# A change to a kernel

A Trainium2 kernel in raw Bass. Each change is traced through the code before it is run; then its result is given, and at the end why.

## The inputs

From the reference program:

~~~python
D_MODEL = 1024
BATCH = 1
SEQ = 1024
DEPTH = 1
GRID_W = 64
MEM_TOKENS = 256
MLSTM_HEADS = 4
MLSTM_QK_DIM = 64
MLSTM_V_DIM = 128
MLSTM_CHUNK = 64
MLSTM_CONV = 5
NA_HEADS = 8
NA_HEAD_DIM = 32
NA_WIN_ROWS = 8
NA_WIN_COLS = 16
MEM_HEADS = 4
MEM_HEAD_DIM = 64
N_BRANCH = 3
D_FF = 4 * D_MODEL
EPS = 1e-6
MLSTM_QK_W = MLSTM_HEADS * MLSTM_QK_DIM
MLSTM_V_W = MLSTM_HEADS * MLSTM_V_DIM
NA_W = NA_HEADS * NA_HEAD_DIM
MEM_W = MEM_HEADS * MEM_HEAD_DIM
IN_SPLITS = (2 * MLSTM_QK_W, MLSTM_V_W, MLSTM_V_W, 2 * MLSTM_HEADS, 2 * MLSTM_HEADS,
             3 * NA_W, MEM_W, N_BRANCH * D_MODEL)
D_IN = sum(IN_SPLITS)
A_DK = 128
A_DV = 128
A_HEADS = D_MODEL // (2 * A_DV)
CONV_K = 4
B_DK = 128
B_DV = 128
B_HEADS = D_MODEL // (2 * B_DV)
ROPE_BASE = 10000.0
CHUNK = 64
N_GROUPS = 8
EXPERTS_PER_GROUP = 8
N_EXPERTS = N_GROUPS * EXPERTS_PER_GROUP
TOP_K = 2
D_EXPERT = 256
A_QK = A_HEADS * A_DK
A_V = A_HEADS * A_DV
A_CONV = 2 * A_QK + A_V
B_QK = B_HEADS * B_DK
def setup_inputs(seed=0):
    out = dict(first_inputs(seed))
    for name, value in second_inputs(seed + 1).items():
        if name != "x":
            out[name + "_2"] = value
    return out
def setup_inputs(seed=0):
    import zlib
    import numpy as np
    out = dict(_drawn_inputs(seed))
    spreads = {}
    factors = {'conv_b': 4.02,
     'b_igate': 8.0,
     'g_na_q': 4.163,
     'g_na_k': 4.412,
     'rpb': 4.382,
     'g_mem': 4.277,
     'g_mem_q': 4.787,
     'g_mem_k': 6.107,
     'attn_norm_2': 3.197,
     'norm_a_2': 6.521,
     'norm_b_2': 8.0,
     'ffn_norm_2': 4.17,
     'final_norm_2': 2.868}
    for name, (base, spread) in spreads.items():
        noise = np.random.default_rng([zlib.crc32(name.encode()), seed]).standard_normal(out[name].shape)
        drawn = base * np.exp(spread * noise) if base else spread * noise
        out[name] = jnp.asarray(drawn.astype(out[name].dtype))
    for name, factor in factors.items():
        out[name] = (out[name] * factor).astype(out[name].dtype)
    return out
~~~

## The kernel

This version passes the check below. Parts that the changes do not touch are left out, as marked.

~~~python
import math
from contextlib import ExitStack
import numpy as np
import concourse.bass as bass
from concourse import mybir
ALU = mybir.AluOpType
ACT = mybir.ActivationFunctionType
AX = mybir.AxisListType
F32 = mybir.dt.float32
I32 = mybir.dt.int32
U32 = mybir.dt.uint32
F32R = mybir.dt.float32r
P = 128
BANK = 512
D = 1024
S = 1024
KT = D // P
TT = S // P
MEM = 256
EPS = 1e-6
D_FF = 4096
M_HEADS, M_QK, M_V, M_CONV = 4, 64, 128, 5
NA_HEADS, NA_HD, GRID_W, WIN_R, WIN_C = 8, 32, 64, 8, 16
# ... lines 24 to 31 left out
        self.sem = ctx.enter_context(nc.semaphore(name))
# ... lines 33 to 42 left out
class Chip:
    def __init__(self, nc, ctx, io):
        self.nc, self.io, self.ctx = nc, io, ctx
        self.psum = ctx.enter_context(nc.psum_tensor("banks", [P, 8, BANK], F32))
        self.raw = ctx.enter_context(nc.sbuf_tensor("raw_weights", [P, KT, HALF], F32))
# ... lines 48 to 56 left out
    def bank(self, i, n=BANK, parts=P):
        return self.psum[0:parts, i, 0:n]
    def sb(self, mem, name, shape, dt=F32):
        return mem.enter_context(self.nc.sbuf_tensor(name, shape, dt))
# ... lines 61 to 65 left out
    def sem(self, mem, name):
        return mem.enter_context(self.nc.semaphore(name))
    def load_chunks(self, sp, upto):
        while self.loaded < min(upto, len(self.chunks)):
            j = self.loaded
            src, kt, n = self.chunks[j]
# ... lines 72 to 98 left out
def split(dve, vector, steps, whole, upper, lower):
    steps.then_wait(dve, take_upper(vector, upper, whole))
# ... lines 101 to 103 left out
C_QK, C_V, C_O, C_NAQK, C_NAV, C_MEMKV = range(0, 12, 2)
# ... lines 105 to 134 left out
def load_const(c, eng, name, shape, landed):
    eng.dma_start(c.k[name][tuple(slice(None) for _ in shape)], c.io["k_" + name]).then_inc(landed, 16)
# ... lines 137 to 145 left out
        def _(sp):
            load(sp, sizes[0::2])
        @block.scalar
        def _(act):
            load(act, sizes[1::2])
            act.wait_ge(c.consts_landed, 16 * c.n_consts)
# ... lines 152 to 173 left out
        block = mem.enter_context(nc.Block())
        @block.sync
        def _(sp):
            for i in range(n):
                if i >= XS:
                    sp.wait_ge(normed, i - XS + 1)
                sp.dma_start(xs[:, i % XS, :], tiles[i][0]).then_inc(landed[i % XS], 16)
                if i == XS - 1:
                    for const, shape in others:
                        load_const(c, sp, const, shape, others_landed)
                if i == XS:
                    c.load_chunks(sp, 1)
            c.load_chunks(sp, 2)
            sp.wait_ge(others_landed, 16 * len(others))
# ... lines 188 to 208 left out
        def _(pl):
            pool.then_wait(pl, nc.gpsimd.memset(half[:, :], -0.5))
            for i in range(n):
                pl.wait_ge(squared, i + 1)
                pool.then_wait(pl, nc.gpsimd.tensor_scalar(ms[:, i:i + 1], ss[:, i:i + 1], 1.0 / D, EPS, ALU.mult, ALU.add))
                nc.gpsimd.tensor_tensor(rstd[:, i:i + 1], ms[:, i:i + 1], half[:, :], ALU.pow).then_inc(rstd_ready, 1)
# ... lines 215 to 241 left out
        def _(pe):
            pe.wait_ge(needed_landed, 16 * len(needed))
            for i in range(n):
                pe.wait_ge(normed, i + 1)
                for g in range(2):
                    b = 2 * i + g
                    if b >= NB:
                        pe.wait_ge(copied, b - NB + 1)
                    for k in range(4):
                        last = nc.tensor.transpose(c.bank(b % NB)[:, k * P:(k + 1) * P],
                                                   xn[:, i % XN, (4 * g + k) * P:(4 * g + k + 1) * P], c.k["ident"][:, :])
                    last.then_inc(transposed, 1)
class TileNorm:
# ... lines 255 to 268 left out
    def row(self, i):
        return self.xn[:, i % self.SLOTS, :]
    def turned(self, i, g):
        return self.c.bank((2 * i + g) % 4).rearrange("p (a b) -> p a b", a=4)
    def square(self, act, i, x):
        if i >= self.SLOTS:
            act.wait_ge(self.transposed, 2 * (i - self.SLOTS + 1))
        self.c.nc.scalar.activation(self.row(i), x, ACT.Square, accum_out=self.ss[:, i:i + 1]).then_inc(self.squared, 1)
# ... lines 277 to 286 left out
    def scale(self, dve, i, x):
# ... lines 288 to 290 left out
        self.c.nc.vector.scalar_tensor_tensor(self.row(i), x, self.rstd[:, i:i + 1], self.gain, ALU.mult, ALU.mult).then_inc(self.normed, 1)
# ... lines 292 to 317 left out
        last = pe.matmul(out, acts[:, k, m * P:(m + 1) * P], w[:, k, :], start=(k == 0), stop=(k == kt - 1))
# ... lines 319 to 321 left out
        last = pe.matmul(out, w[:, k, c0:c0 + P], acts[:, k, t0:t0 + nt], start=(k == 0), stop=(k == kt - 1))
    return last
PASSES = ((0, 0), (0, 1), (1, 0))
def split_tokens(pe, bank, acts, pair, w, kt=KT):
# ... lines 326 to 338 left out
def split_channels(pe, out, acts, t0, nt, w, c0, kt=KT):
    for k in range(kt):
        for x, y in PASSES:
            last = pe.matmul(out, w[x][:, k, c0:c0 + P].bitcast(F32R), acts[y][:, k, t0:t0 + nt].bitcast(F32R),
# ... lines 343 to 349 stand in the diff
        whole_back = c.sem(mem, "in1_whole_back")
        product = c.sem(mem, "in1_product")
        copied = c.sem(mem, "in1_copied")
        rows_taken = c.sem(mem, "in1_rows_taken")
        padded = c.sem(mem, "in1_padded")
        conv_done = c.sem(mem, "in1_conv_done")
        silu_done = c.sem(mem, "in1_silu_done")
# ... lines 357 to 362 stand in the diff
        block = mem.enter_context(nc.Block())
        I, X, T1, DCUM, A, M, W, WS = range(8)
        @block.sync
        def _(sp):
            c.load_chunks(sp, C_NAQK + 2)
        @block.tensor
        def _(pe):
            for th in range(2):
                for k in range(KT):
                    for x, y in PASSES:
                        last = nc.tensor.matmul(c.psum[0:WIDTH, th, :], w_if[x][:, k, :].bitcast(F32R),
# ... lines 374 to 376 left out
            for i in range(8):
# ... lines 378 to 382 left out
                split_channels(nc.tensor, c.bank((i + 2) % 8), hT, i % 2 * BANK, BANK, c.parts(j), i // 2 % 2 * P).then_inc(product, 1)
# ... lines 384 to 395 left out
        def _(act):
            for i in range(24):
                g = i + 2
                if i == 4:
                    act.wait_ge(x_ready, 1)
                    s_act.then_wait(act, nc.scalar.activation(row(T1), row(T1), ACT.Exp, scale=-1.0))
# ... lines 402 to 409 stand in the diff
                        nc.scalar.activation(qkT[:, ch, :], qkT[:, ch, :], ACT.Silu, bias=c.k["conv1_b"][:, ch:ch + 1]).then_inc(silu_done, 1)
                act.wait_ge(product, g + 1)
                if i in (3, 7, 15, 23):
                    act.sem_inc(c.used, 1)
                b = c.bank(g % 8 if i < 8 else i % 8)
                if i < 8:
                    dst = qk_raw[:, i // 2, PAD + (i % 2) * BANK:PAD + (i % 2 + 1) * BANK]
                elif i < 16:
                    dst, b = v_sb[:, i - 8, :, 0:M_V], b.rearrange("p (h v) -> p h v", h=M_HEADS)
                else:
                    dst = og[:, i - 16, :]
                nc.scalar.activation(dst, b, ACT.Sigmoid if i >= 16 else ACT.Copy).then_inc(copied, 1)
        @block.vector
        def _(dve):
# ... lines 424 to 427 left out
            for th in range(2):
# ... lines 429 to 431 left out
                nc.vector.tensor_copy(row(X)[:, cols], c.psum[32:40, th, :]).then_inc(rows_taken, 1)
            dve.wait_ge(rows_taken, 2)
            s_dve.then_wait(dve, nc.vector.tensor_scalar(row(X), row(X), c.k["b_if"][:, 1:2], None, ALU.add))
            nc.vector.scalar_tensor_tensor(row(T1), row(X), -1.0, row(X), ALU.mult, ALU.max).then_inc(x_ready, 1)
            c.split_chunk(dve, C_V)
            dve.wait_ge(logf_ready, 1)
            s_dve.then_wait(dve, nc.vector.scalar_tensor_tensor(row(X), row(X), 0.0, row(T1), ALU.min, ALU.subtract))
            s_dve.then_wait(dve, nc.vector.tensor_tensor_scan(row(DCUM), c.k["ones"][0:8, 0:1].to_broadcast([8, S]), row(X), 0.0, ALU.mult, ALU.add))
            s_dve.then_wait(dve, nc.vector.scalar_tensor_tensor(row(DCUM), row(X), c.k["dir8"][:, 1:2], row(DCUM), ALU.mult, ALU.add))
            s_dve.then_wait(dve, nc.vector.scalar_tensor_tensor(row(A), row(DCUM), c.k["dir8"][:, 0:1], row(I), ALU.mult, ALU.add))
# ... lines 442 to 444 left out
            s_dve.then_wait(dve, nc.vector.tensor_scalar(row(T1), row(T1), c.k["dir8"][:, 2:3], None, ALU.mult))
            s_dve.then_wait(dve, nc.vector.scalar_tensor_tensor(row(M), row(X), c.k["dir8"][:, 3:4], row(T1), ALU.mult, ALU.add))
# ... lines 447 to 449 left out
            s_dve.then_wait(dve, nc.vector.tensor_scalar(m_end[:, :], by_chunk(M)[:, :, P - 1], forth, None, ALU.mult))
            s_dve.then_wait(dve, nc.vector.scalar_tensor_tensor(m_end[:, :], by_chunk(M)[:, :, 0], back, m_end[:, :], ALU.mult, ALU.add))
            s_dve.done(nc.vector.tensor_scalar(m_ref[:, 1:TT], m_end[:, 0:TT - 1], forth, None, ALU.mult))
            s_dve.then_wait(dve, nc.vector.tensor_scalar(m_ref[:, 0:1], row(M)[:, 0:1], forth, None, ALU.mult))
            s_dve.done(nc.vector.scalar_tensor_tensor(m_ref[:, 0:TT - 1], m_end[:, 1:TT], back, m_ref[:, 0:TT - 1], ALU.mult, ALU.add))
            s_dve.then_wait(dve, nc.vector.scalar_tensor_tensor(m_ref[:, TT - 1:TT], row(M)[:, S - 1:S], back, m_ref[:, TT - 1:TT],
# ... lines 456 to 460 left out
            nc.vector.tensor_tensor(dec_row, m_ref[:, :], m_end[:, :], ALU.subtract).then_inc(m_ready, 1)
            c.split_chunk(dve, C_V + 1)
            dve.wait_ge(copied, 8)
            for ch in range(4):
                if ch == 2:
                    c.split_chunk(dve, C_O)
                for i in range(M_CONV):
                    src = qk_raw[:, ch, i:i + S]
                    if i == 0:
                        ins = nc.vector.tensor_scalar(qkT[:, ch, :], src, c.k["conv1"][:, ch, 0:1], None, ALU.mult)
                    else:
                        ins = nc.vector.scalar_tensor_tensor(qkT[:, ch, :], src, c.k["conv1"][:, ch, i:i + 1],
                                                             qkT[:, ch, :], ALU.mult, ALU.add)
# ... lines 474 to 477 left out
            for m in range(TT):
                dve.wait_ge(product, 18 + m + 1)
                cols = slice(m * P, (m + 1) * P)
                nc.vector.tensor_tensor(whole[:, :, cols], hT[0][:, :, cols], hT[1][:, :, cols], ALU.add).then_inc(whole_back, 1)
# ... lines 482 to 488 stand in the diff
    N = 2 * TT
    DONE = TT
    with ExitStack() as mem:
        r_den = c.sb(mem, "ml_den", [P, 2, 4])
        half = c.sb(mem, "ml_half", [P, M_HEADS])
        at = 0
        def part(*shape):
            nonlocal at
            n = math.prod(shape)
            at += n
            names = " ".join("abcd"[:len(shape)])
            return work[:, at - n:at].rearrange(f"p ({names}) -> p {names}", **dict(zip("abcd", shape)))
        state = part(2, 2, V1)
        junk = part(M_V)
        cols = part(3, TT, 8)
        dec = part(2, 2, TT)
        ss, ms, rstd = (part(TT, M_HEADS) for _ in range(3))
        weights = part(4, M_HEADS, P)
# ... lines 507 to 512 stand in the diff
        s_pool = Steps(nc, mem, "ml_pool_steps")
        s_act = Steps(nc, mem, "ml_act_steps")
        cols_there = c.sem(mem, "ml_cols_there")
# ... lines 516 to 527 stand in the diff
        state_ready = c.sem(mem, "ml_state_ready")
        r_ready = c.sem(mem, "ml_r_ready")
        first_taken = c.sem(mem, "ml_first_direction_taken")
        second_taken = c.sem(mem, "ml_second_direction_taken")
# ... lines 532 to 535 left out
        block = mem.enter_context(nc.Block())
        I, X, T1, DCUM, A, M, W, WS = range(8)
        def unit(n):
            return n % 2, n // 2 if n % 2 == 0 else TT - 1 - n // 2
        def chunk(j):
            return slice(j * P, (j + 1) * P)
        def heads_of(i):
            return [(2 * i + b, b, slice(b * M_QK, (b + 1) * M_QK)) for b in range(2)]
# ... lines 544 to 546 left out
            return c.bank(out_bank(n) + h % 2)[:, h // 2 * V1:h // 2 * V1 + M_V]
        def h_of(t, h):
            return hs[:, t // 2, t % 2, h * M_V:(h + 1) * M_V]
        def place(h):
# ... lines 551 to 575 stand in the diff
                    pe.wait_ge(weighted, n)
                for i in range(2):
                    for h, b, rows_of in heads_of(i):
                        last = nc.tensor.matmul(SCORES[:, b, i * P:(i + 1) * P], qkT[rows_of, 2 + i, chunk(j)],
                                                qkT[rows_of, i, chunk(j)], start=True, stop=True)
# ... lines 581 to 588 left out
            def turn_h(m):
                t = unit(m)[1]
                pe.wait_ge(gated, m - DONE + 1)
                for h in range(M_HEADS):
                    last = nc.tensor.transpose(c.bank(m - DONE)[:, h * P:(h + 1) * P], h_of(t, h), c.k["ident"][:, :])
                last.then_inc(hT_there, 1)
            for which, r in ((0, A), (1, T1), (2, WS)):
                for m in range(TT):
                    nc.tensor.transpose(c.bank(4)[:, which * 64 + m * 8:which * 64 + m * 8 + 8], row(r)[:, chunk(m)], c.k["ident"][0:8, 0:8])
            for d in range(2):
                for i in range(2):
                    for h, b, half_rows in heads_of(i):
# ... lines 601 to 618 stand in the diff
                    pe.wait_ge(cols_ready, 2)
                elif n == 1:
                    pe.wait_ge(k_ready, 4)
                elif n < DONE + 2:
# ... lines 623 to 625 left out
                if n < N - 2:
# ... lines 627 to 631 left out
                if n >= 2:
                    pe.wait_ge(q_ready, n - 1)
                    pe.wait_ge(state_ready, n - 1)
                pe.wait_ge(weighted, n + 1)
                for i in range(2):
                    for h, b, rows_of in heads_of(i):
                        if n >= 2:
                            nc.tensor.matmul(c.bank(out_bank(n) + b)[:, i * V1:(i + 1) * V1], q_scaled[rows_of, n % 2, i, :],
                                             state[rows_of, d, i, :], start=True, stop=False)
                    for h, b, _ in heads_of(i):
# ... lines 642 to 649 stand in the diff
                turn_h(m)
        @block.scalar
        def _(act):
# ... lines 653 to 663 stand in the diff
                act.wait_ge(hT_there, m - DONE + 1)
                nc.scalar.activation(qkT[:, :, chunk(unit(m)[1])], c.bank(m - DONE).rearrange("p (a n) -> p a n", a=4), ACT.Copy)
            exps(0)
            exps(1)
            for n in range(N):
                t = unit(n)[1]
                if n + 2 < N:
# ... lines 671 to 688 left out
        def _(pl):
            s_pool.then_wait(pl, nc.gpsimd.memset(half[:, :], -0.5))
            def select(n):
                d, _ = unit(n)
                pl.wait_ge(exp_done, n + 1)
                sign = 1 if d == 0 else -1
                nc.gpsimd.affine_select(out=weights[:, n % 4, :, :], in_=weights[:, n % 4, :, :], compare_op=ALU.is_ge, fill=0.0,
                                        base=0, pattern=[[0, M_HEADS], [sign, P]], channel_multiplier=-sign).then_inc(masked, 1)
            def weigh_k(n):
# ... lines 698 to 703 left out
                nc.gpsimd.tensor_tensor(k_weighted[:, n % 4, :, :], k_rows[:, j, :].rearrange("p (h e) -> p h e", h=M_HEADS),
                                        ws_col[:, j, 4 * d:4 * d + 4].unsqueeze(2).to_broadcast([P, M_HEADS, M_QK]), ALU.mult).then_inc(kw_ready, 1)
# ... lines 706 to 718 left out
        def _(dve):
            dve.wait_ge(cols_there, 1)
# ... lines 721 to 726 left out
            def weigh(n):
                dve.wait_ge(scores_there, n + 1)
                dve.wait_ge(masked, n + 1)
                w = weights[:, n % 4, :, :].rearrange("p (b i) t -> p b (i t)", b=2)
# ... lines 731 to 740 stand in the diff
                dve.wait_ge(out_there, n + 1)
                for i in range(2):
                    new = c.bank(out_bank(n) + i)[:, 2 * V1:3 * V1]
                    old = state[:, d, i, :]
# ... lines 745 to 752 left out
            def finish(n):
# ... lines 754 to 765 left out
                dve.wait_ge(first_taken, N - n)
# ... lines 767 to 794 left out
def attention_inputs(c, whole, hT, memT, naT, v_na, qmT, kmT, v_mem):
# ... lines 796 to 803 left out
    with ExitStack() as mem:
# ... lines 805 to 822 left out
        block = mem.enter_context(nc.Block())
        @block.sync
        def _(sp):
            c.load_chunks(sp, C_BRANCH + 1)
# ... lines 827 to 865 left out
        def _(act):
            for i, (j, m, w, *_) in enumerate(units):
# ... lines 868 to 873 left out
                part = b[:, 0:w] if j != C_NAV else b[:, 256:512]
# ... lines 875 to 881 left out
                nc.scalar.activation(sq[:, i % NS, 0:w], part, ACT.Square).then_inc(taken, 1)
        @block.gpsimd
        def _(pl):
            pool.then_wait(pl, nc.gpsimd.memset(half[:, :], -0.5))
            for i, (_, _, w, hd, *_) in enumerate(units):
                g = w // hd
                pl.wait_ge(summed, i + 1)
                pool.then_wait(pl, nc.gpsimd.tensor_scalar(ms[:, i, 0:g], ss[:, i, 0:g], 1.0 / hd, EPS, ALU.mult, ALU.add))
                nc.gpsimd.tensor_tensor(rstd[:, i, 0:g], ms[:, i, 0:g], half[:, :].to_broadcast([P, g]), ALU.pow).then_inc(rstd_ready, 1)
        @block.vector
        def _(dve):
# ... lines 893 to 900 left out
            for m in range(TT):
                cols = slice(m * P, (m + 1) * P)
                split(dve, nc.vector, V, whole[:, :, cols], hT[0][:, :, cols], hT[1][:, :, cols]).then_inc(h_split, 1)
# ... lines 904 to 929 left out
def bias_at(t):
    first, second = (window_row(r) - r + WIN_R - 1 for r in (2 * t, 2 * t + 1))
    return NA_EDGE if first == second else first * GRID_W
def attention(c, naT, v_na, qmT, kmT, v_mem, hnT, hcT, tables):
# ... lines 934 to 942 left out
    for kind, _, hp in units:
# ... lines 944 to 946 left out
    with ExitStack() as mem:
# ... lines 948 to 959 left out
        exp_done = c.sem(mem, "at_exp_done")
# ... lines 961 to 966 left out
        block = mem.enter_context(nc.Block())
        def place(head):
            return head % len(tables)
# ... lines 970 to 974 left out
        def _(sp):
            sp.dma_start(v_odd[0:64, :, :], v_na[64:P, 0:TT - 1, :]).then_inc(odd_there, 16)
            sp.dma_start(v_odd[64:P, :, :], v_na[0:64, 1:TT, :]).then_inc(odd_there, 16)
            for head in range(NA_HEADS):
                if head >= len(tables):
                    earlier = head - len(tables)
                    last = units.index(("na", TT - 1, earlier // 2))
                    sp.wait_ge(biased, 2 * na_before(last) + earlier % 2 + 1)
                sp.dma_start(tables[place(head)], c.io["na_bias"][head]).then_inc(bias_there[place(head)], 16)
        @block.tensor
        def _(pe):
            def score(u):
                kind, t, hp = units[u]
# ... lines 988 to 1016 left out
            def values(u):
                kind, t, hp = units[u]
# ... lines 1019 to 1032 left out
                else:
                    if u == units.index(("na", 0, 1)):
                        pe.wait_ge(odd_there, 32)
                    for e in range(2):
                        row = window_row(2 * t + e)
# ... lines 1038 to 1057 left out
        def _(dve):
            def maximum(u):
                kind, t, hp = units[u]
# ... lines 1061 to 1085 left out
            def take(u):
                kind, t, hp = units[u]
# ... lines 1088 to 1101 left out
        def _(act):
            def exps(u):
                kind = units[u][0]
# ... lines 1105 to 1107 left out
                for j in range(2):
                    w = MEM if kind == "mem" else WINDOW
                    p = sc[:, u % NS, j, 0:w]
                    src = c.bank(2 * (u % 2) + j, MEM) if kind == "mem" else p
# ... lines 1112 to 1132 left out
        block = mem.enter_context(nc.Block())
        @block.tensor
        def _(pe):
            for i, (src, dst, m, w) in enumerate(units):
                if i >= NB:
                    pe.wait_ge(copied, i - NB + 1)
                for k in range(w // P):
                    last = nc.tensor.transpose(c.bank(i % NB)[:, k * P:(k + 1) * P], src[:, m, k * P:(k + 1) * P], c.k["ident"][:, :])
                last.then_inc(turned, 1)
        @block.vector
        def _(dve):
            for i, (src, dst, m, w) in enumerate(units):
                dve.wait_ge(turned, i + 1)
                to = dst[:, 0:w // P, m * P:(m + 1) * P]
                b = c.bank(i % NB)[:, 0:w].rearrange("p (a b) -> p a b", b=P)
                if upper is None:
                    nc.vector.tensor_copy(to, b).then_inc(copied, 1)
                else:
                    up = upper[i // TT][:, 0:w // P, m * P:(m + 1) * P]
                    take_upper(nc.vector, up, b).then_inc(upper_taken, 1)
                    dve.wait_ge(upper_taken, i + 1)
                    take_lower(nc.vector, to, b, up).then_inc(copied, 1)
# ... lines 1155 to 1168 left out
        block = mem.enter_context(nc.Block())
        @block.sync
        def _(sp):
            for i in range(12):
                n, b = i // 3, i % 3
                w = branches[b][1]
                if i >= 2:
                    sp.wait_ge(multiplied, 4 * (i - 1))
                sp.dma_start(pw[:, i % 2, 0:w.shape[0] // P, :],
                             w[:, n * HALF:(n + 1) * HALF].rearrange("(k p) n -> p k n", p=P)).then_inc(pw_there[i % 2], 16)
                c.load_chunks(sp, C_BRANCH + i + 2)
            c.load_chunks(sp, C_OUT + 2)
        @block.tensor
        def _(pe):
            for i, (n, b, ch, th) in enumerate(parts):
                q = i // 4
                if i % 4 == 0:
                    c.wait_split(pe, C_BRANCH + q)
                    pe.wait_ge(pw_there[q % 2], 16 * (q // 2 + 1))
                if i >= NB:
                    pe.wait_ge(multiplied, i - NB + 1)
                split_channels(nc.tensor, c.bank(i % NB), hT, th * BANK, BANK, c.parts(C_BRANCH + q), ch * P).then_inc(gate_there, 1)
                acts, w = branches[b]
                mm_channels(nc.tensor, c.bank(NB + i % NB), acts, th * BANK, BANK, pw[:, q % 2, :, :], ch * P,
                            kt=w.shape[0] // P).then_inc(proj_there, 1)
        @block.scalar
        def _(act):
            for i in range(len(parts)):
                act.wait_ge(gate_there, i + 1)
                if i % 4 == 3:
                    act.sem_inc(c.used, 1)
                if i >= 3:
                    act.wait_ge(multiplied, i - 2)
                nc.scalar.activation(gate[:, i % 3, :], c.bank(i % NB), ACT.Sigmoid).then_inc(gate_done, 1)
# ... lines 1203 to 1220 left out
def project_norm(c, name, acts, j0, x_sb, residual, gain, whole=None, hT=None, keep=None, logits=None):
# ... lines 1222 to 1240 left out
        block = mem.enter_context(nc.Block())
        @block.sync
        def _(sp):
            sp.dma_start(x_sb[:, :, :], residual.rearrange("(t p) n -> p t n", p=P)).then_inc(x_there, 16)
            sp.dma_start(gain_row[:, :], gain).then_inc(norm.gain_there, 16)
            if logits is not None:
                sp.dma_start(w_router[:, :, :], c.io["k_w_router"]).then_inc(router_there, 16)
            c.load_chunks(sp, j0 + 5)
            if keep is not None:
                for i in range(TT):
                    sp.wait_ge(kept, i + 1)
                    sp.dma_start(keep[i * P:(i + 1) * P, :], kt[:, i % 2, :]).then_inc(kept_stored[i % 2], 16)
                for i in range(2):
                    sp.wait_ge(kept_stored[i], 16 * (TT // 2))
# ... lines 1255 to 1315 left out
        def _(pl):
            norm.roots(pl)
# ... lines 1318 to 1365 left out
        block = mem.enter_context(nc.Block())
# ... lines 1367 to 1369 left out
        def _(sp):
            c.load_chunks(sp, C_IN2 + 1)
            sp.wait_ge(c.used, C_FFN + 8 * QUARTERS - 1)
            sp.dma_start(norm.gain, gain).then_inc(norm.gain_there, 16)
            c.load_chunks(sp, C_IN2 + 2)
            for m in range(TT):
                sp.wait_ge(added, LAST + m + 1)
                sp.dma_start(x_rows[m * P:(m + 1) * P, :], x_sb[:, m, :]).then_inc(x_stored, 16)
            sp.wait_ge(x_stored, 16 * TT)
# ... lines 1379 to 1431 left out
        def _(pl):
            norm.roots(pl)
# ... lines 1434 to 1469 left out
def delta_inputs(c, hT, qkv, gate, small, ss, conv):
# ... lines 1471 to 1473 left out
    with ExitStack() as mem:
# ... lines 1475 to 1489 left out
        block = mem.enter_context(nc.Block())
        NB = 4
        @block.sync
        def _(sp):
            c.load_chunks(sp, C_IN2 + 9)
# ... lines 1495 to 1583 left out
        def _(dve):
# ... lines 1585 to 1593 left out
            for ch in range(NCH):
# ... lines 1595 to 1600 left out
                for i in range(A_CONV_K):
                    src = raw[:, ch % 2, i:i + S].rearrange("p (a b) -> p a b", a=2)
# ... lines 1603 to 1627 left out
LEVELS = 6
# ... lines 1629 to 1632 left out
def delta_rule(c, qkv, o, small, ss, scratch, ring):
    nc = c.nc
    H, C = A_HEADS, TT
    with ExitStack() as mem:
# ... lines 1637 to 1642 left out
        M = ring[:, 0:LEVELS * 256].rearrange("p (l n) -> p l n", l=LEVELS)
        AT, F_0, F_1 = (ring[:, 1536 + i * BANK:1536 + (i + 1) * BANK] for i in range(3))
        T, U, X = (ring[:, 3072 + i * 256:3072 + (i + 1) * 256] for i in range(3))
# ... lines 1646 to 1658 left out
        A = Steps(nc, mem, "dr_act_steps")
# ... lines 1660 to 1665 left out
        block = mem.enter_context(nc.Block())
# ... lines 1667 to 1995 left out
def retention_inputs(c, hT, q, k, v, gate, tables):
    nc = c.nc
    cos, sin = tables
    with ExitStack() as mem:
# ... lines 2000 to 2005 left out
        block = mem.enter_context(nc.Block())
        FIRST = C_IN2 + 8
        @block.sync
        def _(sp):
            sp.dma_start(cos[:, :, :], c.io["t_cos"]).then_inc(tables_there, 16)
            sp.dma_start(sin[:, :, :], c.io["t_sin"]).then_inc(tables_there, 16)
            c.load_chunks(sp, C_OUT2 + 1)
        @block.tensor
        def _(pe):
            for n in range(4):
                for r in range(2):
                    j = FIRST + 2 * n + r
                    c.wait_split(pe, j)
                    for m in range(TT):
                        if n and r == 0:
                            pe.wait_ge(taken, TT * (n - 1) + m + 1)
                        last = split_rows(nc.tensor, c.bank(m), hT, m, c.wide_parts(j), r)
                        if r:
                            last.then_inc(product, 1)
                    if r == 0:
                        last.then_inc(c.used, 1)
        @block.vector
        def _(dve):
            def heads_of(ap):
                return ap.rearrange("p (h d) -> p h d", h=4)
            dve.wait_ge(tables_there, 32)
            for n in range(4):
                c.split_chunk(dve, FIRST + 2 * n + 1)
                for m in range(TT):
# ... lines 2035 to 2038 left out
                    else:
# ... lines 2040 to 2044 left out
                        else:
                            dst, part = (q, k)[n][:, m, :], tmp[:, i % 2, :]
# ... lines 2047 to 2063 left out
        def _(act):
            for m in range(TT):
                i = 3 * TT + m
                act.wait_ge(product, i + 1)
                if m == TT - 1:
                    act.sem_inc(c.used, 1)
                nc.scalar.activation(gate[:, m, :], c.bank(m), ACT.Silu).then_inc(taken, 1)
# ... lines 2071 to 2088 left out
        block = mem.enter_context(nc.Block())
        @block.sync
        def _(sp):
            sp.dma_start(decay[:, :, :], c.io["t_decay"]).then_inc(s["decay"], 16)
# ... lines 2093 to 2138 left out
        def _(act):
            for m in range(C):
                if m:
                    act.wait_ge(s["o_there"], m)
                for i, dst in enumerate((kT, qdT)):
                    act.wait_ge(s["turned"], 2 * m + i + 1)
                    nc.scalar.activation(dst, c.bank(i), ACT.Copy).then_inc(s["turned_copied"], 1)
                act.wait_ge(s["o_there"], m + 1)
                for h in range(H):
                    if 4 * m + h:
                        act.wait_ge(s["o_squared"], 4 * m + h)
                    nc.scalar.activation(junk, head(c.bank(4 + m % 2), h), ACT.Square, accum_out=oss[:, m, h:h + 1]).then_inc(s["o_squared"], 1)
# ... lines 2151 to 2181 left out
    units, at = [], 0
# ... lines 2183 to 2194 left out
class Experts:
# ... lines 2196 to 2210 left out
    def load_gate_up(self, sp, slot, expert):
        io = self.c.io
        for dst, w in ((self.gate, "w_gate_2"), (self.up, "w_up_2")):
            src = io[w][bass.ds(expert, 1), :, :].rearrange("e (p k) n -> p (e k) n", k=KT)
            sp.dma_start(dst[slot], src).then_inc(self.first_landed[slot], 16)
    def load_down(self, eng, slot, expert):
        src = self.c.io["w_down_2"][bass.ds(expert, 1), :, :].rearrange("e (k p) n -> p (e k) n", p=P)
        eng.dma_start(self.down[slot], src).then_inc(self.down_landed[slot], 16)
def route(c, lg, experts, weights, of_token, to_pick):
    nc = c.nc
    with ExitStack() as mem:
        def t(name, *shape, dt=F32):
            return c.sb(mem, "ro_" + name, [P, *shape], dt)
        E, NG, PG = N_EXPERTS, N_GROUPS, PER_GROUP
# ... lines 2225 to 2231 left out
        M = t("M", TT, E)
        earlier = t("earlier", TT + 1, E)
# ... lines 2234 to 2238 left out
        row = t("row", 4 * E + 1)
# ... lines 2240 to 2264 left out
        block = mem.enter_context(nc.Block())
        @block.sync
        def _(sp):
            sp.wait_ge(order_ready, 1)
            for i in range(EARLY):
                expert = experts.number(sp, slice(i, i + 1))
                experts.load_gate_up(sp, i, expert)
                experts.load_down(sp, i, expert)
        @block.gpsimd
        def _(pl):
            nc.gpsimd.memset(experts.xg[:, :, :], 0.0).then_inc(cleared, 1)
            pl.wait_ge(cleared, 1)
# ... lines 2277 to 2298 left out
        def _(act):
            act.wait_ge(gdiff_ready, 1)
            nc.scalar.activation(gdiff[:, :, :], gdiff[:, :, :], ACT.Exp).then_inc(exps_ready, 1)
            act.wait_ge(e21_ready, 1)
            nc.scalar.activation(e21[:, :, :], e21[:, :, :], ACT.Exp).then_inc(exps_ready, 1)
# ... lines 2304 to 2418 left out
def run_experts(c, experts, h_rows, y_rows, of_token, to_pick):
    nc = c.nc
    HT = D_EXPERT // P
    BANKS = (2, 6)
    xg = experts.xg
    with ExitStack() as mem:
        experts.add_place(c.sb(mem, f"expert_{SLOTS - 1}", [P, 3 * KT * D_EXPERT])[:, :])
        idx = c.sb(mem, "ex_idx", [P, 2], U32)
        at = c.sb(mem, "ex_at", [P, 2], U32)
# ... lines 2428 to 2430 left out
        hT = c.sb(mem, "ex_hT", [P, HT, P])
# ... lines 2432 to 2446 left out
        stored = [c.sem(mem, f"ex_y_stored_{i}") for i in range(2)]
        passed_pe, passed_pool = (c.sem(mem, "ex_passed_" + n) for n in ("pe", "pool"))
        block = mem.enter_context(nc.Block())
# ... lines 2450 to 2488 left out
        def _(pl):
            def gather(col, q, count, released):
# ... lines 2491 to 2496 left out
                nc.gpsimd.indirect_dma_start(
                    out=xg[:, q, :], out_offset=None, in_=h_rows,
                    in_offset=bass.IndirectOffsetOnAxis(ap=idx[:, q:q + 1], axis=0),
                    bounds_check=S - 1, oob_is_err=False).then_inc(x_there[q], 16)
            def scatter(col, q, count, before):
                if before is not None:
                    pl.wait_ge(stored[q], before)
# ... lines 2504 to 2509 left out
                nc.gpsimd.indirect_dma_start(
                    out=y_rows, out_offset=bass.IndirectOffsetOnAxis(ap=at[:, q:q + 1], axis=0),
                    in_=y[:, q, :], in_offset=None,
                    bounds_check=2 * S - 1, oob_is_err=False).then_inc(stored[q], 16)
# ... lines 2514 to 2523 left out
            pl.wait_ge(stored[1], n * 16 + LAST // 2 * 16)
            pl.sem_inc(passed_pool, 1)
            pl.wait_ge(stored[0], (LAST + 1) // 2 * 16)
            pl.sem_inc(passed_pool, 1)
        @block.tensor
        def _(pe):
# ... lines 2530 to 2537 left out
            def first(q, i, parts):
# ... lines 2539 to 2597 left out
        def _(act):
# ... lines 2599 to 2601 left out
            def one(u, q, n, parts, ahead, ahead_q):
# ... lines 2603 to 2608 left out
                nc.scalar.activation(hT[:, :, :].rearrange("p f r -> p (f r)"), c.bank(3)[:, 0:D_EXPERT], ACT.Copy).then_inc(hT_ready, 1)
                act.wait_ge(y_first, u + 1)
                if not isinstance(n, int) or n:
                    act.wait_ge(stored[q], n * 16)
# ... lines 2613 to 2622 left out
        def _(dve):
# ... lines 2624 to 2626 left out
            def one(u, q, n, parts, ahead, ahead_q):
# ... lines 2628 to 2633 left out
                if not isinstance(n, int) or n:
                    dve.wait_ge(stored[q], n * 16)
# ... lines 2636 to 2644 left out
def combine(c, x_sb, y_rows, weights, out):
    nc = c.nc
    with ExitStack() as mem:
# ... lines 2648 to 2658 left out
        stored = c.sem(mem, "co_stored")
        block = mem.enter_context(nc.Block())
        @block.gpsimd
        def _(pl):
            G.then_wait(pl, nc.gpsimd.memset(half[:, :], -0.5))
            for m in range(TT):
                pl.wait_ge(squared, m + 1)
                G.then_wait(pl, nc.gpsimd.tensor_scalar(rstd[:, m:m + 1], ss[:, m:m + 1], 1.0 / D, EPS, ALU.mult, ALU.add))
                nc.gpsimd.tensor_tensor(rstd[:, m:m + 1], rstd[:, m:m + 1], half[:, :], ALU.pow).then_inc(rstd_ready, 1)
        @block.vector
        def _(dve):
# ... lines 2670 to 2673 left out
            for m in range(TT):
                dve.wait_ge(rows_there[m], 16)
                for k in range(2):
# ... lines 2677 to 2679 left out
                    nc.vector.scalar_tensor_tensor(x, g[:, m, k, :], weights[:, k, m:m + 1], x, ALU.mult, ALU.add).then_inc(summed, 1)
# ... lines 2681 to 2684 left out
        def _(act):
            for m in range(TT):
                act.wait_ge(summed, 2 * m + 2)
                if m >= 2:
                    act.wait_ge(squared, m - 1)
                nc.scalar.activation(junk[:, m % 2, :], x_sb[:, m, :], ACT.Square, accum_out=ss[:, m:m + 1]).then_inc(squared, 1)
        @block.sync
        def _(sp):
            for m in range(TT):
                sp.dma_start(g[:, m, :, :], y_rows[2 * m * P:2 * (m + 1) * P, :].rearrange("(p k) n -> p k n", k=2)).then_inc(rows_there[m], 16)
            for m in range(TT):
                sp.wait_ge(normed, m + 1)
                sp.dma_start(out[0, m * P:(m + 1) * P, :], x_sb[:, m, :]).then_inc(stored, 16)
            sp.wait_ge(stored, 16 * TT)
# ... lines 2699 to 2703 left out
        def _(pl):
            start = 0
            for i in range(1, len(ids) + 1):
                if i == len(ids) or ids[i] != ids[i - 1] + 1:
                    pl.sem_clear(range(ids[start], ids[i - 1] + 1))
                    start = i
def build(nc, io, out):
    with ExitStack() as ctx:
# ... lines 2712 to 2717 left out
        hmT = flat[:, 0:4 * S].rearrange("p (k n) -> p k n", k=4)
        memT = flat[:, 4 * S:6 * S].rearrange("p (k n) -> p k n", k=KT)
        hnT = flat[:, 4 * S:6 * S].rearrange("p (k n) -> p k n", k=2)
        hcT = flat[:, 6 * S:8 * S].rearrange("p (k n) -> p k n", k=2)
        upper_0, hT, lower, hT_2 = c.same_place(ctx, ("hT_upper_0", "hT", "hT_lower", "hT_2"), [P, KT, S])
        work = ctx.enter_context(ExitStack())
        ring, dr_ring, c.split_ring = c.same_place(work, ("na_bias_tables", "dr_scratch", "split_weights"), [P, RING, 2, KT, HALF])
        with ExitStack() as b1:
            with ExitStack() as ml:
# ... lines 2727 to 2730 left out
                lower_0, ml_work = c.same_place(ml, ("hT_lower_0", "ml_work"), [P, KT * S + 2 * S])
                lower_0 = lower_0[:, 0:KT * S].rearrange("p (k n) -> p k n", k=KT)
                w_if = [c.sb(ml, "in1_w_if_" + n, [P, KT, WIDTH])[:, :, :] for n in ("upper", "lower")]
                with ExitStack() as n1:
                    needed += place_consts(c, n1, [("g_mix_row", [P, D])])
                    others += place_consts(c, n1, [("g_mem_row", [P, D])])
                    tiles = [(x_rows[i * P:(i + 1) * P, :], c.k["g_mix_row"][:, :], lower_0, i * P) for i in range(TT)]
                    tiles += [(mem_rows[i * P:(i + 1) * P, :], c.k["g_mem_row"][:, :], memT, i * P) for i in range(MEM // P)]
                    first_norm(c, "n1", tiles, TT, upper_0, needed, others, w_if)
                qk_raw = c.sb(ml, "qk_raw", [P, 4, S + M_CONV - 1])
                v_sb = c.sb(ml, "v_m", [P, TT, M_HEADS, M_V + 1])
# ... lines 2742 to 2758 stand in the diff
                naT = c.sb(at, "naT", [P, 4, S])
                v_na = c.sb(at, "v_na", [P, TT, 256])
                qmT = c.sb(at, "qmT", [P, 2, S])
                kmT = c.sb(at, "kmT", [P, 2, MEM])
                v_mem = c.sb(at, "v_mem", [P, MEM // P, 256])
                attention_inputs(c, hT, h_parts, memT, naT, v_na, qmT, kmT, v_mem)
                ring = ring.rearrange("p r i k n -> p (r i k n)")
                tables = [ring[:, i * NA_TABLE:(i + 1) * NA_TABLE] for i in range(5)]
                attention(c, naT, v_na, qmT, kmT, v_mem, hnT, hcT, tables)
# ... lines 2768 to 2808 left out
        with ExitStack() as moe:
            weights = c.sb(moe, "mo_weights", [P, 2, TT])
# ... lines 2811 to 2839 left out
    for r, at in enumerate(by_size()):
        sizes[at] = r
    for u, unit in enumerate(UNITS):
        for s, at in enumerate(unit):
# ... lines 2844 to 2870 left out
    return np.ascontiguousarray(np.repeat(g, P, axis=0))
# ... lines 2872 to 2875 left out
def window_bias(rpb):
# ... lines 2877 to 2881 left out
    first = np.clip(col - WIN_C // 2, 0, GRID_W - WIN_C)
    at = np.arange(NA_TABLE)[None]
# ... lines 2884 to 2888 left out
def kernel(**inputs):
# ... lines 2890 to 2901 left out
    w_if = a["w_in"][0][:, IN1["gates_if"]:IN1["gates_if"] + 16].reshape(KT, P, 16).transpose(1, 0, 2)
# ... lines 2903 to 2926 left out
    for name, v in arrays.items():
        v = np.ascontiguousarray(v)
        feeds["in_" + name] = v
        io[name] = nc.dram_tensor("in_" + name, v.shape, mybir.dt.from_np(v.dtype), kind="ExternalInput").ap()
# ... lines 2931 to 2934 left out
~~~

## The check

Each version is built for the chip and then run in the instruction-level simulator with its race detector on. The run must end, and the outputs must be finite and agree with the reference within bounds. A version can fail by a data race, a semaphore race, a deadlock, NaN or inf, wrong values, a read of memory that it has not written, or a refusal by the build. The simulator fills memory that was never written with NaN and refuses most reads of bytes that still belong to an earlier tile. The race detector takes semaphore waits and drains, with what follows from them, as order. Queue order serves between TensorE's matmuls and transposes, except in the row-tile case below; on another engine it does not order a compute instruction's write after an earlier compute instruction's read, whatever the distance. It also counts as data races, when nothing orders them, two engines on one PSUM bank and 32-partition quadrant, reads included; two matmuls from different row tiles of one tiling mode into one bank and quadrant; and two Pool instructions in which different Q7 cores both read or both write the same 16 partitions, the cores being counted from each operand's start partition. A wait on an engine's compute instruction covers its earlier compute instructions. Most reads of SBUF or PSUM bytes last written under another tensor's name are refused, padding included.

## Change 1, to the kernel above

~~~diff
--- before.py
+++ after.py
@@ -343,7 +343,7 @@
                              start=(k == 0 and x == y), stop=(k == kt - 1 and x == 1))
     return last
 WIDTH = 40
-def mlstm_inputs(c, hT, w_if, whole, qk_raw, qkT, v_sb, og, row, dec_row):
+def mlstm_inputs(c, hT, w_if, whole, qk_raw, qkT, v_sb, og, row, dec_row, m_dram, w_dram, stored):
     nc = c.nc
     PAD = M_CONV // 2
     with ExitStack() as mem:
@@ -357,6 +357,7 @@
         x_ready = c.sem(mem, "in1_x_ready")
         logf_ready = c.sem(mem, "in1_logf_ready")
         m_ready = c.sem(mem, "in1_m_ready")
+        w_ready = c.sem(mem, "in1_w_ready")
         s_dve = Steps(nc, mem, "in1_dve_steps")
         s_act = Steps(nc, mem, "in1_act_steps")
         m_end, m_ref = (c.sb(mem, "in1_m_" + n, [8, TT]) for n in ("end", "ref"))
@@ -402,8 +403,17 @@
                     nc.scalar.activation(row(T1), row(T1), ACT.Ln, bias=1.0).then_inc(logf_ready, 1)
                 if i == 15:
                     act.wait_ge(m_ready, 1)
-                    for r in (T1, W, WS):
+                    nc.scalar.activation(row(W), row(W), ACT.Exp).then_inc(w_ready, 1)
+                    for r in (T1, WS):
                         nc.scalar.activation(row(r), row(r), ACT.Exp)
+                    for d in range(2):
+                        nc.scalar.dma_start(m_dram[d].rearrange("j h t -> h j t"),
+                                            row(M, 4 * d, 4).rearrange("p (j t) -> p j t", t=P)).then_inc(stored, 16)
+                    act.wait_ge(w_ready, 1)
+                    for d in range(2):
+                        for i in range(2):
+                            nc.scalar.dma_start(w_dram[d, :, :, i, :].rearrange("j b t -> b j t"),
+                                                row(W, 4 * d + 2 * i, 2).rearrange("p (j t) -> p j t", t=P)).then_inc(stored, 16)
                     nc.scalar.activation(dec_row, dec_row, ACT.Exp)
                     for ch in range(4):
                         act.wait_ge(conv_done, ch + 1)
@@ -482,7 +492,7 @@
                 dve.wait_ge(copied, 16 + m + 1)
                 nc.vector.tensor_tensor(og[:, m, :], og[:, m, :], c.k["g_mlstm"][:, :], ALU.mult)
             c.split_chunk(dve, C_NAQK)
-def mlstm(c, qk_raw, qkT, v_sb, og, row, work, dec_row):
+def mlstm(c, qk_raw, qkT, v_sb, og, row, work, dec_row, m_dram, w_dram, stored, m_ring):
     nc = c.nc
     PAD = M_CONV // 2
     V1 = M_V + 1
@@ -507,6 +517,7 @@
         k_rows = part(TT, 2 * P)
         k_weighted = part(4, M_HEADS, M_QK)
         q_scaled = part(2, 2, P)
+        w_ring = part(4, 2, P)
         a_col, em_col, ws_col = (cols[:, i, :, :] for i in range(3))
         hs = qk_raw[:, :, PAD:PAD + S].rearrange("p c (t n) -> p c t n", n=BANK)
         s_dve = Steps(nc, mem, "ml_dve_steps")
@@ -516,12 +527,12 @@
         cols_ready = c.sem(mem, "ml_cols_ready")
         k_turned = c.sem(mem, "ml_k_turned")
         k_ready = c.sem(mem, "ml_k_ready")
-        mrow_there = c.sem(mem, "ml_mrow_there")
+        m_there = [c.sem(mem, f"ml_m_there_{i}") for i in range(4)]
+        w_there = [c.sem(mem, f"ml_w_there_{i}") for i in range(4)]
         exp_done = c.sem(mem, "ml_exp_done")
         masked = c.sem(mem, "ml_masked")
         scores_there = c.sem(mem, "ml_scores_there")
         weighted = c.sem(mem, "ml_weighted")
-        decay_there = c.sem(mem, "ml_decay_there")
         q_ready = c.sem(mem, "ml_q_scaled")
         kw_ready = c.sem(mem, "ml_k_weighted")
         out_there = c.sem(mem, "ml_out_there")
@@ -551,25 +562,33 @@
             return 2 * (h % 2) + h // 2
         SCORES = c.psum[:, 2:4, 0:HALF]
         K_PAIRS = [(j, TT - 1 - j) for j in range(TT // 2)]
+        @block.sync
+        def _(sp):
+            def place_m(n):
+                d, j = unit(n)
+                src = m_dram[d, j].rearrange("h t -> (h t)").partition_broadcast(P)
+                nc.sync.dma_start(m_ring[:, n % 4, :], src).then_inc(m_there[n % 4], 16)
+            def place_w(n):
+                d, j = unit(n)
+                for b in range(2):
+                    src = w_dram[d, j, b].rearrange("i t -> (i t)").partition_broadcast(M_QK)
+                    nc.sync.dma_start(w_ring[b * M_QK:(b + 1) * M_QK, n % 4, :, :].rearrange("p i t -> p (i t)"), src).then_inc(w_there[n % 4], 16)
+            sp.wait_ge(stored, 6 * 16)
+            for n in range(2):
+                place_m(n)
+            for n in range(2, 4):
+                place_w(n)
+            sp.wait_ge(cols_there, 1)
+            for n in range(2, 4):
+                place_m(n)
+            for n in range(4, N):
+                sp.wait_ge(exp_done, n - 3)
+                place_m(n)
+                if n >= 6:
+                    sp.wait_ge(q_ready, n - 5)
+                place_w(n)
         @block.tensor
         def _(pe):
-            def m_rows(n):
-                d, j = unit(n)
-                if n:
-                    pe.wait_ge(exp_done, n)
-                for h in range(M_HEADS):
-                    last = nc.tensor.matmul(c.bank(0)[:, h * P:(h + 1) * P], c.k["pick8"][:, 4 * d + h, :], row(M)[:, chunk(j)],
-                                            start=True, stop=True)
-                last.then_inc(mrow_there, 1)
-            def decays(n):
-                d, j = unit(n)
-                if n > 2:
-                    pe.wait_ge(q_ready, n - 2)
-                for i in range(2):
-                    for h, b, half_rows in heads_of(i):
-                        last = nc.tensor.matmul(c.psum[half_rows, 1, i * P:(i + 1) * P], c.k["pick8"][:, 4 * d + h, 0:M_QK],
-                                                row(W)[:, chunk(j)], start=True, stop=True)
-                last.then_inc(decay_there, 1)
             def scores(n):
                 d, j = unit(n)
                 if n:
@@ -601,18 +620,12 @@
                         last = nc.tensor.matmul(c.psum[half_rows, 5, (2 * d + i) * TT:(2 * d + i + 1) * TT], c.k["pick8"][:, 4 * d + h, 0:M_QK],
                                                 dec_row, start=True, stop=True)
             last.then_inc(cols_there, 1)
-            m_rows(0)
             scores(0)
             turn_k(0)
-            m_rows(1)
             for p in range(1, 4):
                 turn_k(p)
             for n in range(N):
                 d, j = unit(n)
-                if n + 2 < N:
-                    m_rows(n + 2)
-                if 2 <= n + 1 < N:
-                    decays(n + 1)
                 if n + 1 < N:
                     scores(n + 1)
                 if n == 0:
@@ -642,8 +655,6 @@
                         last = nc.tensor.matmul(c.bank(out_bank(n) + b)[:, i * V1:(i + 1) * V1], weights[:, n % 4, place(h), :],
                                                 v_sb[:, j, h, :], start=(n < 2), stop=True)
                 last.then_inc(out_there, 1)
-            pe.wait_ge(exp_done, N)
-            pe.wait_ge(q_ready, N - 2)
             for m in range(DONE, N):
                 if m - DONE >= 4:
                     pe.wait_ge(second_taken, DONE - 1 if m - DONE < 6 else DONE)
@@ -653,11 +664,11 @@
             act.wait_ge(cols_ready, 2)
             def exps(n):
                 d, j = unit(n)
-                act.wait_ge(mrow_there, n + 1)
+                act.wait_ge(m_there[n % 4], 16 * (n // 4 + 1))
                 if n >= 4:
                     act.wait_ge(out_there, n - 3)
                 for h in range(M_HEADS):
-                    last = nc.scalar.activation(weights[:, n % 4, place(h), :], c.bank(0)[:, h * P:(h + 1) * P], ACT.Exp,
+                    last = nc.scalar.activation(weights[:, n % 4, place(h), :], m_ring[:, n % 4, h * P:(h + 1) * P], ACT.Exp,
                                                 bias=a_col[:, j, 4 * d + h:4 * d + h + 1], scale=-1.0)
                 last.then_inc(exp_done, 1)
             def copy_out(m):
@@ -731,10 +742,10 @@
                 nc.vector.scalar_tensor_tensor(w, SCORES, M_QK ** -0.5, w, ALU.mult, ALU.mult).then_inc(weighted, 1)
             def scale_q(n):
                 j = unit(n)[1]
-                dve.wait_ge(decay_there, n - 1)
+                dve.wait_ge(w_there[n % 4], 32 * (n // 4 + (1 if n % 4 >= 2 else 0)))
                 if n >= 4:
                     dve.wait_ge(out_there, n - 1)
-                nc.vector.scalar_tensor_tensor(q_scaled[:, n % 2, :, :], c.bank(1)[:, 0:2 * P].rearrange("p (i t) -> p i t", i=2),
+                nc.vector.scalar_tensor_tensor(q_scaled[:, n % 2, :, :], w_ring[:, n % 4, :, :],
                                                M_QK ** -0.5, qkT[:, 0:2, chunk(j)], ALU.mult, ALU.mult).then_inc(q_ready, 1)
             def update(n):
                 d, j = unit(n)
@@ -2742,17 +2753,22 @@
                 og = c.sb(ml, "og", [P, TT, BANK])
                 m_row = c.sb(ml, "ml_m_row", [8, S])
                 dec_row = c.sb(ml, "ml_dec_row", [8, TT])[:, :]
-                def row(i):
+                m_dram = nc.dram_tensor("ml_m_rows", (2, TT, M_HEADS, P), F32, kind="Internal").ap()
+                w_dram = nc.dram_tensor("ml_w_rows", (2, TT, 2, 2, P), F32, kind="Internal").ap()
+                stored = c.sem(ml, "ml_rows_stored")
+                def row(i, at=0, n=8):
+                    part = slice(at, at + n)
                     if i == 5:
-                        return m_row[:, :]
+                        return m_row[part, :]
                     if i >= 6:
-                        return hcT[0:8, i - 6, :]
+                        return hcT[part, i - 6, :]
                     if i in (2, 4):
-                        at = KT * S + i // 4 * S
-                        return ml_work[0:8, at:at + S]
-                    return og[0:8, :, :].rearrange("p t n -> p (t n)")[:, i * S:(i + 1) * S]
-                mlstm_inputs(c, [upper_0, lower_0], w_if, hT, qk_raw, hmT, v_sb, og, row, dec_row)
-                mlstm(c, qk_raw, hmT, v_sb, og, row, ml_work, dec_row)
+                        first = KT * S + i // 4 * S
+                        return ml_work[part, first:first + S]
+                    return og[part, :, :].rearrange("p t n -> p (t n)")[:, i * S:(i + 1) * S]
+                mlstm_inputs(c, [upper_0, lower_0], w_if, hT, qk_raw, hmT, v_sb, og, row, dec_row, m_dram, w_dram, stored)
+                mlstm(c, qk_raw, hmT, v_sb, og, row, ml_work, dec_row, m_dram, w_dram, stored,
+                      hcT.rearrange("p k n -> p (k n)").rearrange("p (a n) -> p a n", a=4))
             h_parts = [c.sb(work, "hT_upper", [P, KT, S])[:, :, :], lower]
             with ExitStack() as at:
                 load_consts(c, at, [("g_heads", [P, 8])])
~~~

### Trace

1. Hunks in order.
- `mlstm_inputs` takes `m_dram, w_dram, stored` and creates semaphore `w_ready`.
- At ACT trip 15, Exp of W moves first. Two DMAs of row M and four of row W follow, each adding 16 to `stored`.
- `mlstm` takes the same three names and `m_ring`. `w_ring = part(4, 2, P)` is new in `work`.
- `mrow_there` and `decay_there` become `m_there[4]` and `w_there[4]`.
- A sync block refills the rings. `m_rows` (bank 0) and `decays` (bank 1) disappear, with their waits and the two waits before `turn_h`.
- `exps` reads `m_ring`; `scale_q` reads `w_ring`.
- `row` gains a partition range. `m_ring` is `hcT` seen as [128, 4, 512].

2. Are the M stores ordered after M's writer? M is written by DVE before `dec_row ... .then_inc(m_ready, 1)`. ACT holds `act.wait_ge(m_ready, 1)`, and a wait on an engine's compute instruction covers its earlier compute instructions. For W, the DMA reads what ACT just wrote. Queue order would not be enough, but `act.wait_ge(w_ready, 1)` stands after the Exp that carries the increment. T1 and WS are not stored. The printed DVE lines after `m_ready` touch qkT, `whole` and `og`, not M or W.

3. Shapes and layout. `m_dram[d].rearrange("j h t -> h j t")` is [4, 8, 128]; `row(M, 4d, 4)` split by t=128 is [4, 8, 128]. For W, `w_dram[d, :, :, i, :]` as b j t is [2, 8, 128], against partitions 4d+2i and 4d+2i+1, so b selects head 2i+b, as `heads_of` does. The reader takes `w_dram[d, j, b]`, 256 values (i, t), and spreads them over partitions 64b to 64b+63. Removed `decays` put head 2i+b on `half_rows` of b at columns i*P, which is the same placement. M gives 512 values ordered h, t; `exps` slices h*P. All 8192 elements of each DRAM tensor are written, so the reads find no unwritten bytes.

4. Is the DRAM read ordered after the write? `stored` receives 2+4 = 6 completions, 96 in all. `sp.wait_ge(stored, 6 * 16)` takes the full total, and the Trainium skill's page on DMA says only the full increment means that all data landed. Six DMAs sharing one semaphore do no harm at the total.

5. Does the ring overwrite live rows? Slot 0 is hcT columns 0..511 and slot 1 is 512..1023, both row W. Slots 2 and 3 are row WS. `place_m(0)` and `place_m(1)` destroy W. Its readers are the four stores, complete at 96, and the `decays` matmuls, now removed. The transposes read A, T1 and WS only. Slots 2 and 3 wait for `cols_there`, incremented by PE after those transposes, which complete in order. The ring's own slot 0 reader comes later. `memT` is flat 4S..6S, disjoint from hcT at 6S..8S. ACT's Exp on WS lies in the earlier block, and PE already reads WS across that boundary before `cols_there`.

6. Does `w_ring` fit beside rows T1 and A? In floats: state 516, junk 128 (644), cols 192 (836), dec 32 (868), three of 32 (964), weights 2048 (3012), k_rows 2048 (5060), k_weighted 1024 (6084), q_scaled 512 (6596), w_ring 1024 (7620). T1 starts at 8192, so `place_w(2)` before `cols_there` overwrites nothing live. No SBUF is added. Each byte of a slot is DMA-written under `ml_work` before `scale_q` reads it.

7. Counts for M. `exps(0..3)` wait 16 on slots 0..3; `exps(4)` waits 32 on slot 0; `exps(15)` waits 64 on slot 3. Each slot sees four DMAs. `place_m(4)` waits `exp_done` 1, so `exps(0)` has finished; `place_m(15)` waits 12, so `exps(11)` has. The refill cannot start before the slot's reader ends, and no later increment can meet an earlier wait.

8. Counts for W. n=2: slot 2, 32*(0+1)=32. n=4: slot 0, 32*1. n=6: slot 2, 32*2=64. n=15: slot 3, 32*(3+1)=128; slot 3 holds n=3,7,11,15, four pairs. n=13: slot 1, 96; n=5,9,13 make three pairs. `q_ready` reaches k-1 after `scale_q(k)`. `place_w(6)` waits 1, which is `scale_q(2)`; `place_w(15)` waits 10, which is `scale_q(11)`. Slots 0 and 1 are fresh at n=4 and 5.

9. Can SP's serial order deadlock? `place_m(n+1)` stands behind `q_ready` n-5, which is `scale_q(n-4)`. That needs w(n-4), already issued, and `out_there` n-5, which is unit n-6. Those need M rows no later than about n-2. At n=10, `place_m(11)` needs `scale_q(6)`, needing the output of unit 4. At the start, `place_m(4)` needs only `exps(0)`. The order of DVE's main loop is not printed, but there are several units of slack.

10. Waits lost from PE. `m_rows` waited `exp_done` n and `decays` waited `q_ready`; both guarded banks 0 and 1, now unused until `turn_h`. Was anything else covered? `scores` keeps `weighted`. The removed `exp_done` N before `turn_h` also preceded `copy_out` writing qkT. PE's last trip waits `q_ready` 14 = N-2 and `weighted` 16, and `weigh` waits `masked`, which follows `exp_done`. Both facts remain implied.

11. `m_rows(1)` also stood before `turn_k(1..3)`, so `exp_done` 1 used to imply `cols_ready` 2. The bank and waits of `turn_k` are left out. Printed waits show `cols_ready` before output 0 and `k_ready` 4 before output 1, which suggests turned keys sit in the second output pair, away from banks 4 and 5. The printed lines show no conflict.

12. Slot reuse without PE pacing: `exps(n)` writes `weights[n % 4]` after `out_there` n-3, so unit n-4 is finished; n=2,3 are fresh. `scale_q(n)` reuses n % 2 after `out_there` n-1, so unit n-2 is finished. These hold by themselves.

13. Operand legality: `scale_q` now has two SBUF inputs, both starting at partition 0. `exps` reads SBUF on ACT. The DMAs are plain fp32 copies on SP and ACT, with repeated sources only and no PSUM side. The last dimension is contiguous, and descriptor counts are tiny.

14. Weighing: the riskiest access is `place_m` over rows W and WS in hcT, closed by `sp.wait_ge(stored, 6 * 16)` and `sp.wait_ge(cols_there, 1)`. Residual doubt lies in the unprinted `turn_k` and DVE loop. The forecast is a pass.

Verdict before the run: it passes the check (chance of passing: 83 in 100).

### Result

The version failed with a data race.

~~~text
PsumBankConflict: PSUM bank conflict (core 0): Activation READ(banks) and the earlier PE WRITE(banks) both use PSUM bank 1, partitions 0-31, and nothing orders them: the earlier instruction is PE instruction #536 and engine Activation is only synchronized with PE instructions through #512.
Prior Instruction I-901 :  PE Matmult out=[dt.float32@banks_set+512:[[4096, 128], [1, 512]]] in=[dt.float32r@split_weights_set+1536:[[8192, 128], [1, 512]], dt.float32r@hT_lower_0_set+3200:[[10240, 128], [1, 128]]] start_tensor_calc=False stop_tensor_calc=False tile_size=(128, 128) tile_position=(0, 0) 
Current Instruction I-1136 : ACT Activation wait:S[in1_product]>=18 out=[dt.float32@qk_raw_set+514:[[4112, 128], [1, 512]]] in=[dt.float32@banks_set+512:[[4096, 128], [1, 512]], 0, 1, 0] func=ActivationFunctionType.Copy  update:S[in1_copied]++1
~~~

## Trying a fix

The message shows an ACT Copy waiting for `in1_product` 18, reading bank 1 and writing `qk_raw` at 514. The wait is `g + 1`, so `g` is 17 and the trip is 15, which should copy bank 7 to `v_sb`. The added `for i in range(2):` around the W stores rebinds the trip's `i` and leaves it at 1. `g` keeps 17, hence `c.bank(g % 8)` is bank 1, `dst` is `qk_raw[:, 0, PAD + 512:]`, offset 514. `if i in (3, 7, 15, 23)` also misses its `c.used` increment. The PE write on bank 1 (512 weight columns, token tile 1) is likely the following product, beyond count 18. A repair must keep trip 15's `i`; renaming the inner index does so. The other added loops overwrite no outer variable used afterwards.

~~~diff
--- before.py
+++ after.py
@@ -412,7 +412,7 @@
                     act.wait_ge(w_ready, 1)
                     for d in range(2):
-                        for i in range(2):
-                            nc.scalar.dma_start(w_dram[d, :, :, i, :].rearrange("j b t -> b j t"),
-                                                row(W, 4 * d + 2 * i, 2).rearrange("p (j t) -> p j t", t=P)).then_inc(stored, 16)
+                        for pair in range(2):
+                            nc.scalar.dma_start(w_dram[d, :, :, pair, :].rearrange("j b t -> b j t"),
+                                                row(W, 4 * d + 2 * pair, 2).rearrange("p (j t) -> p j t", t=P)).then_inc(stored, 16)
                     nc.scalar.activation(dec_row, dec_row, ACT.Exp)
                     for ch in range(4):
~~~

With `i` still 15, the copy reads bank 7 into `v_sb`, its wait of 18 matches that product, and `c.used` is incremented again. The six stores and their total of 96 are unchanged, so the patch adds no count or space. The risk is a second fault in `mlstm`, which the first run had not reached: ring refills, lost PE waits or left-out `turn_k` lines. The printed ring counts and refill waits agree, so a pass is likely. Chance of passing: 86 in 100.

The patched version passed the check.

The patched version passed, so the rebinding of `i` was the fault and the rename cures it; the chip was not tried. No order is added and nothing of the change is given up. One guess needs mending: the PE write is not "the following product". Its token tile 1 points to trip 17's product, which takes `product` to 20; the following one is trip 16's. That reading rests partly on left-out PE lines.

## Why change 1 failed

Two engines on one bank and quadrant need an order; the check and the Trainium skill's PSUM page both say so. Before the change, trip 15's wait covered the product in the bank it read, bank 7.

A chip would meet the same fault: `v_sb[:, 7]` is not written in its trip, bank 1 may collide with the matmul, and the missed `c.used` increment may stall chunk loading (not run).

The trace in hindsight. Step 3 checked the address arithmetic of `w_dram[d, :, :, i, :]` but did not ask what value the added loop leaves in `i`. Step 2 covered the stores and the `w_ready` order, and no step visited the rest of trip 15 after the new DMAs.

The printed code was enough. `for i in range(24)` opens the loop, and below the insertion stand `if i in (3, 7, 15, 23)`, `c.bank(g % 8 if i < 8 else i % 8)` and `if i < 8:`. Running trip 15 to its last line shows all three taking the wrong branch.

The weighing in step 14 named the ring refill as the riskiest access. The orders behind it, in steps 4 and 5, hold; the fault lay in the block that feeds the ring.

To carry over. When a change inserts a Python loop into the body of an unrolled loop, compare its variable names with the outer ones and run that trip to its end with the value the inner loop leaves behind.
